# A change to a kernel

A Trainium2 kernel in Tile. Each change is traced through the code before it is run; then its result is given, and at the end why.

## The inputs

From the reference program:

~~~python
D_MODEL = 1024
BATCH = 1
SEQ = 256
DEPTH = 2
CTX_LEN = 256
GRID_W = 64
GLA_HEADS = 4
GLA_KEY = D_MODEL // 2
GLA_VAL = D_MODEL
GLA_DK = GLA_KEY // GLA_HEADS
GLA_DV = GLA_VAL // GLA_HEADS
GLA_GATE_RANK = 16
GLA_TAU = 16.0
GLA_CHUNK = 64
MLA_HEADS = D_MODEL // 128
MLA_Q_RANK = 3 * D_MODEL // 8
MLA_KV_RANK = D_MODEL // 4
MLA_NOPE = 128
MLA_ROPE = 64
MLA_V = 128
MLA_SCALE = (MLA_NOPE + MLA_ROPE) ** -0.5
ROPE_F = MLA_ROPE // 4
ROPE_BASE = 10000.0
Q_BLOCK = 128
CONV_CH = D_MODEL
CONV_WIDTH = 31
D_FF = 128 * ((8 * D_MODEL // 3 + 127) // 128)
FFN_CONV_WIDTH = 3
DN_ALPHA = (2.0 * DEPTH) ** 0.25
DN_BETA = (8.0 * DEPTH) ** -0.25
NORM_EPS = 1e-6
IN_SPLITS = (GLA_KEY, GLA_KEY, GLA_VAL, GLA_VAL, GLA_GATE_RANK, GLA_GATE_RANK,
             MLA_Q_RANK, MLA_KV_RANK, MLA_ROPE, 2 * CONV_CH, 3 * D_MODEL)
N_IN = sum(IN_SPLITS)
kernel_name = 'hybrid_gla_mla_conformer_dit_trunk'
~~~

The reference program's inputs, by name, type and shape:

~~~text
x: float32 [1, 256, 1024]
c: float32 [1, 1024]
ctx: float32 [1, 256, 1024]
c_ctx: float32 [1024]
w_ada: float32 [2, 1024, 6144]
b_ada: float32 [2, 6144]
w_in: float32 [2, 1024, 8928]
b_in: float32 [2, 8928]
gla_wa_f: float32 [2, 16, 512]
gla_ba_f: float32 [2, 512]
gla_wa_b: float32 [2, 16, 512]
gla_ba_b: float32 [2, 512]
gla_norm_g: float32 [2, 1024]
gla_wo: float32 [2, 1024, 1024]
mla_q_norm: float32 [2, 384]
mla_kv_norm: float32 [2, 256]
mla_wuq: float32 [2, 384, 1536]
mla_wukv: float32 [2, 256, 2048]
mla_wo: float32 [2, 1024, 1024]
conv_dw: float32 [2, 31, 1024]
conv_db: float32 [2, 1024]
conv_ln_g: float32 [2, 1024]
conv_ln_b: float32 [2, 1024]
conv_wo: float32 [2, 1024, 1024]
w_out: float32 [2, 1024, 1024]
ln1_g: float32 [2, 1024]
ln1_b: float32 [2, 1024]
ffn_wup: float32 [2, 1024, 5632]
ffn_dw: float32 [2, 3, 5632]
ffn_db: float32 [2, 5632]
ffn_wdown: float32 [2, 2816, 1024]
ln2_g: float32 [2, 1024]
ln2_b: float32 [2, 1024]
~~~

## The kernel

This version passes the check below. Parts that the changes do not touch are left out, as marked.

~~~python
from contextlib import ExitStack, contextmanager, nullcontext
import numpy as np
import concourse.bass as bass
import concourse.tile as tile
from concourse import mybir
F32 = mybir.dt.float32
F32R = mybir.dt.float32r
U8 = mybir.dt.uint8
AF = mybir.ActivationFunctionType
ALU = mybir.AluOpType
AX = mybir.AxisListType
P = 128
L = 2
CTX = 256
T = 512
NCOL = 63
NF = 22
ALPHA = (2.0 * L) ** 0.25
EPS = 1e-6
TAU = 16.0
MSCALE = 192.0 ** -0.5
C_FB, C_K, C_Q, C_CQ, C_CKV, C_KR, C_CONV, C_R, C_GATE = 0, 1, 5, 9, 12, 14, 15, 31, 39
_o = 0
VO = {}
for _n, _w in (("b_in", NCOL), ("b_ada", 48), ("gng", 8), ("qn", 3), ("kvn", 2), ("cdw", 248), ("cdb", 8),
               ("clg", 8), ("clb", 8), ("l1g", 8), ("l1b", 8), ("l2g", 8), ("l2b", 8), ("fdw", 132), ("fdb", 44)):
    VO[_n] = _o
    _o += _w
NV = _o
CO = {}
_o = 0
for _n, _w in (("ident", 128), ("ones", 128), ("o1024", 128), ("triF", 128),
               ("triB", 128), ("sF", 128), ("sB", 128), ("perm", 128), ("ropeC", 256), ("ropeS", 256), ("sel", 2),
               ("o16", 2)):
    CO[_n] = _o
    _o += _w
NC_ = _o
def host_consts():
    c = np.zeros((P, NC_), np.float32)
    def put(n, a):
        c[:, CO[n]:CO[n] + a.shape[1]] = a
    i = np.arange(P)
    put("ident", np.eye(P, dtype=np.float32))
    put("ones", np.ones((P, P), np.float32))
    put("o1024", np.full((P, P), 1.0 / 1024, np.float32))
    put("triF", (i[:, None] <= i[None, :]).astype(np.float32) / TAU)
    put("triB", (i[:, None] >= i[None, :]).astype(np.float32) / TAU)
    put("sF", (i[:, None] > i[None, :]).astype(np.float32) / TAU)
    put("sB", (i[:, None] < i[None, :]).astype(np.float32) / TAU)
    pm = np.zeros((P, P), np.float32)
    for o in range(P):
        if (o // 16) % 2 == 0:
            pm[o + 16, o] = -1.0
        else:
            pm[o - 16, o] = 1.0
    put("perm", pm)
    t = np.arange(256)
    inv = np.float32(10000.0) ** (np.float32(-2.0) * np.arange(16, dtype=np.float32) / np.float32(32.0))
    pos = np.stack([t // 64, t % 64]).astype(np.float32)
    ch = np.arange(P) % 64
    ang = pos[ch // 32][:, :] * inv[ch % 16][:, None]
    put("ropeC", np.cos(ang).astype(np.float32))
    put("ropeS", np.sin(ang).astype(np.float32))
    sel = np.zeros((P, 2), np.float32)
    for j in range(4):
        for m in range(2):
            sel[32 * j + m, m] = 1.0
    put("sel", sel)
    put("o16", np.full((P, 2), 1.0 / TAU, np.float32))
    m = np.zeros((P, 7, P), np.float32)
    for li, s in enumerate((64, 32, 16, 8, 4, 2, 1)):
        m[:, li] = (i[:, None] // (2 * s) == i[None, :] // (2 * s)) & (i[:, None] // s != i[None, :] // s)
    return c, m
def host_pack(inp):
    f = {k: np.asarray(v) for k, v in inp.items()}
    out = {}
    x = np.concatenate([f["ctx"][0], f["x"][0]], 0)
    out["xT"] = x.T.reshape(8, P, T)
    cc = np.stack([f["c_ctx"], f["c"][0]], -1)
    out["cT"] = cc.reshape(8, P, 2).transpose(1, 0, 2)
    def cols(w, fill):
        z = lambda n, v=0.0: np.full(w.shape[:-1] + (n,), v, np.float32)
        sl = lambda a, b: w[..., a:b]
        fb = [sl(3072, 3088), z(1, fill), z(15), sl(3088, 3104), z(1, fill), z(15)]
        parts = fb + fb
        parts += [sl(512, 1024), sl(0, 512), sl(3104, 3488), sl(3488, 3744), sl(3744, 3808), sl(3744, 3808)]
        for i in range(8):
            parts += [sl(3808 + i * P, 3808 + (i + 1) * P), sl(4832 + i * P, 4832 + (i + 1) * P)]
        parts += [sl(2048, 3072), sl(5856, 8928)]
        return np.concatenate(parts, -1)
    def blocked(w):
        l, k, n = w.shape
        return w.reshape(l, k // P, P, n // P, P).transpose(0, 3, 2, 1, 4).reshape(l, n // P, P, k)
    def fm(v):
        return v.reshape(L, -1, P).transpose(0, 2, 1)
# ... lines 96 to 99 left out
    up = f["ffn_wup"].reshape(L, 1024, 2, NF, P).transpose(0, 1, 3, 2, 4).reshape(L, 1024, 2 * NF * P)
    out["w_up"] = blocked(up)
    out["w_down"] = blocked(f["ffn_wdown"])
    uq = f["mla_wuq"].reshape(L, 3, P, 4, 2, 192)
    uq = np.concatenate([uq[..., 0, :P], uq[..., 1, :P], uq[..., 0, P:], uq[..., 1, P:]], -1)
    out["w_uq"] = uq.reshape(L, 3, P, 4, 3, P).transpose(0, 3, 2, 4, 1, 5).reshape(L, 4, P, 1152)
    kv = f["mla_wukv"].reshape(L, 2, P, 4, 2, 2, P)
    kn = kv[..., 0, :].transpose(0, 3, 2, 4, 1, 5).reshape(L, 4, P, 512)
    vv = kv[..., 1, :].transpose(0, 3, 2, 1, 4, 5).reshape(L, 4, P, 512)
    out["w_ukv"] = np.concatenate([kn, vv], -1)
    wa = np.zeros((L, P, 512), np.float32)
    for r0 in (0, 64):
        wa[:, r0:r0 + 16] = f["gla_wa_f"]
        wa[:, r0 + 16] = f["gla_ba_f"]
        wa[:, r0 + 32:r0 + 48] = f["gla_wa_b"]
        wa[:, r0 + 48] = f["gla_ba_b"]
    out["wa"] = wa
    out["v_b"] = f["b_in"][:, None, 1024:2048]
    vec = np.zeros((L, P, NV), np.float32)
    def put(n, a):
        vec[:, :, VO[n]:VO[n] + a.shape[2]] = a
    put("b_in", fm(cols(f["b_in"], 1.0)))
    put("b_ada", fm(f["b_ada"]))
    put("gng", fm(f["gla_norm_g"]))
    put("qn", fm(f["mla_q_norm"]))
    put("kvn", fm(f["mla_kv_norm"]))
    put("cdw", f["conv_dw"].reshape(L, 31, 8, P).transpose(0, 3, 2, 1).reshape(L, P, 248))
    put("cdb", fm(f["conv_db"]))
    put("clg", fm(f["conv_ln_g"]))
    put("clb", fm(f["conv_ln_b"]))
    put("l1g", fm(f["ln1_g"]))
    put("l1b", fm(f["ln1_b"]))
    put("l2g", fm(f["ln2_g"]))
    put("l2b", fm(f["ln2_b"]))
    put("fdw", f["ffn_dw"].reshape(L, 3, 2, NF, P).transpose(0, 4, 3, 2, 1).reshape(L, P, 132))
    put("fdb", f["ffn_db"].reshape(L, 2, NF, P).transpose(0, 3, 2, 1).reshape(L, P, 44))
    out["vec"] = vec
    out["cst"], out["lmask"] = host_consts()
    return {k: np.ascontiguousarray(v) for k, v in out.items()}
class Nul:
    shape = (P, T)
    def __getattr__(self, n):
        return self
    def __call__(self, *a, **k):
        return self
    def __getitem__(self, i):
        return self
    def __enter__(self):
        return self
    def __exit__(self, *a):
        return False
class Trunk:
    PFD, PFS = 3, 2
    BOOST = 400
    LATER = 600
    RC = (1.0, 2.4, 1.8)
    def __init__(self, tc, a, out, ctx, plan, dbg=None):
        self.a, self.out = a, out
        self.dbg = dbg or {}
        self.cnt = 0
        self.bg, self.inbg = [], False
        self.plan, self.noted, self.nul = plan, [], Nul()
        if plan is None:
            self.tc = self.nc = self.cp = self.vp = self.wr = self.wh = self.wl = self.sp = self.bp = self.hp = self.nul
            self.stp = self.sm = self.pg = self.pm = self.dp = self.a = self.out = self.nul
            self.dbg = {}
            return
        self.nc, self.tc = tc.nc, tc
        self.wi, self.wnext, self.wraw, self.wready = 0, [0, 0], {}, {}
        pool = lambda name, bufs, **k: ctx.enter_context(tc.tile_pool(name=name, bufs=bufs, **k))
        self.cp = pool("cp", 1)
        self.vp = pool("vp", 2)
        self.wr = pool("wr", 4)
        self.wh = pool("wh", 3)
        self.wl = pool("wl", 3)
        self.sp = pool("sp", 13)
        self.bp = pool("bp", 28)
        self.hp = pool("hp", 2)
        self.stp = pool("stp", 6)
        self.sm = pool("sm", 8)
        self.pg = pool("pg", 2, space=bass.MemoryType.PSUM)
        self.pm = pool("pm", 6, space=bass.MemoryType.PSUM)
        self.dp = pool("dp", 1, space=bass.MemoryType.DRAM)
    def nm(self, s):
        self.cnt += 1
        return f"{s}{self.cnt}"
    def s(self, n="s", dt=F32):
        return self.sp.tile([P, T], dt, tag="s", name=self.nm(n))
    def d(self, n="d", dt=F32):
        return self.bp.tile([P, 2, T], dt, tag="d", name=self.nm(n))
    def psg(self):
        return self.pg.tile([P, T], F32, tag="g", name=self.nm("pg"))
    def psm(self):
        return self.pm.tile([P, T], F32, tag="m", name=self.nm("pm"))
    def small(self, w):
        return self.sm.tile([P, w], F32, tag=f"sm{w}", name=self.nm("sm"))
    def dump(self, name, ap):
        if name in self.dbg:
            self.nc.sync.dma_start(self.dbg[name], ap)
    def vec(self, n, i=0, w=1):
        o = VO[n] + i
        return self.v[:, o:o + w]
    def c(self, n):
        w = {"ropeC": 256, "ropeS": 256, "sel": 2, "o16": 2}.get(n, 128)
        return self.cst[:, CO[n]:CO[n] + w]
    def wload(self, *key, raw=False):
        if self.plan is None:
            self.noted.append(key + (raw,))
            return self.nul, self.nul
        i = self.wi
        assert self.plan[i] == key + (raw,)
        self.wi += 1
        while self.wnext[0] <= min(i + self.PFD, len(self.plan) - 1):
            self.wfetch(self.wnext[0])
            self.wnext[0] += 1
        while self.wnext[1] <= min(i + self.PFS, len(self.plan) - 1):
            self.wsplit(self.wnext[1])
            self.wnext[1] += 1
        return self.wready.pop(i)
    def wfetch(self, i):
        *key, c0, n, raw = self.plan[i]
        src = self.a[key[0]]
        for k in key[1:]:
            src = src[k]
        t = self.wr.tile([P, 1024], F32, tag="wr", name=self.nm("wr"))
        self.nc.sync.dma_start(t[:, :n], src[:, c0:c0 + n])
        self.wraw[i] = t
    def first(self):
        return self.tc.high_priority(self.BOOST)
    @contextmanager
    def later(self):
        if self.plan is None:
            yield
            return
        p = self.tc.cur_priority
        self.tc.cur_priority = p + self.LATER
        yield
        self.tc.cur_priority = p + (self.tc.cur_priority - p - self.LATER)
    def wsplit(self, i):
        nc = self.nc
        *key, c0, n, raw = self.plan[i]
        t = self.wraw.pop(i)
        if raw:
            self.wready[i] = t, None
            return
        hi = self.wh.tile([P, 1024], F32R, tag="wh", name=self.nm("wh"))
        lo = self.wl.tile([P, 1024], F32R, tag="wl", name=self.nm("wl"))
        with self.first():
            nc.scalar.copy(hi[:, :n], t[:, :n])
            nc.vector.tensor_tensor(lo[:, :n], t[:, :n], hi[:, :n].bitcast(F32), ALU.subtract)
        self.wready[i] = hi, lo
    def mm3(self, ps, pairs):
        n = len(pairs)
        for i, (wh, wl, xh, xl) in enumerate(pairs):
            self.nc.tensor.matmul(ps, wh, xh, start=(i == 0), stop=False)
            self.nc.tensor.matmul(ps, wh, xl, start=False, stop=False)
            self.nc.tensor.matmul(ps, wl, xh, start=False, stop=(i == n - 1))
    def split(self, src, n, bias=None, names="x"):
        nc = self.nc
        w = self.d(names, F32R)
        hi, lo = w[:, 0, :], w[:, 1, :]
        nc.scalar.copy(hi[:, :n], src)
        nc.vector.tensor_tensor(lo[:, :n], src, hi[:, :n].bitcast(F32), ALU.subtract)
        return hi, lo
    def proj(self, col, c0, n):
        self.tick()
        wh, wl = self.wload("w_in", self.l, col, 0, 1024)
        ps = self.psg()
        self.mm3(ps[:, :n], [(wh[:, k * P:(k + 1) * P], wl[:, k * P:(k + 1) * P],
                              self.xh[k][:, c0:c0 + n], self.xl[k][:, c0:c0 + n]) for k in range(8)])
        return ps[:, :n]
    def square(self, which, m, yh, yl, n):
        self.tick()
        wh, wl = self.wload("w_sq", self.l, which, m, 0, 1024)
        ps = self.psg()
        self.mm3(ps[:, :n], [(wh[:, k * P:(k + 1) * P], wl[:, k * P:(k + 1) * P],
                              yh[k][:, :n], yl[k][:, :n]) for k in range(8)])
        return ps[:, :n]
    def sumsq(self, ps, x, i, last):
        nc = self.nc
        n = x.shape[-1]
        q = self.s("sq")
        nc.scalar.activation(q[:, :n], x, AF.Square)
        nc.tensor.matmul(ps[:, :n], self.c("ones"), q[:, :n], start=(i == 0), stop=last)
    def rstd(self, ps, nf, n):
        nc = self.nc
        nb = n // P
        dg = self.s("dg")
        idb = self.c("ident").unsqueeze(1).to_broadcast([P, nb, P])
        dg3 = dg[:, :n].rearrange("p (b t) -> p b t", t=P)
        nc.vector.tensor_tensor(dg3, ps[:, :n].rearrange("p (b t) -> p b t", t=P), idb, ALU.mult)
        va = self.small(4)
        nc.vector.tensor_reduce(va[:, :nb], dg3, AX.X, ALU.add)
        nc.vector.tensor_scalar(va[:, :nb], va[:, :nb], 1.0 / nf, EPS, ALU.mult, ALU.add)
        rs = self.small(4)
        nc.gpsimd.tensor_tensor(rs[:, :nb], va[:, :nb], self.mhalf[:, :nb], ALU.pow)
        nc.vector.tensor_tensor(dg3, idb, rs[:, :nb].unsqueeze(2).to_broadcast([P, nb, P]), ALU.mult)
        ps2 = self.psm()
        nc.tensor.matmul(ps2[:, :n], self.c("ones"), dg[:, :n], start=True, stop=True)
        return ps2[:, :n]
    def centre(self, r, n):
        nc = self.nc
        acc = self.s("macc")
        nc.vector.tensor_tensor(acc[:, :n], r[0][:, :n], r[1][:, :n], ALU.add)
        for i in range(2, 8):
            nc.vector.tensor_tensor(acc[:, :n], acc[:, :n], r[i][:, :n], ALU.add)
        ps = self.psm()
        nc.tensor.matmul(ps[:, :n], self.c("o1024"), acc[:, :n], start=True, stop=True)
        pv = self.psm()
        for i in range(8):
# ... lines 310 to 312 left out
    def ada_bg(self, l, blocks, mod):
        nc = self.nc
        for b in blocks:
            pa = self.psm()
            for q in range(4):
                raw = self.wload("w_ada", l, b, q, 0, 1024, raw=True)[0]
                for x in range(2):
                    k = 2 * q + x
                    j = k % 4
                    nc.tensor.matmul(pa[32 * j:32 * j + 32, :], self.sc[:, k, :], raw[:, x * T:(x + 1) * T],
                                     start=(k < 4), stop=(k >= 4))
                if q < 3:
                    yield
            self.ada_out(l, b, mod, pa)
            yield
    def ada_out(self, l, b, mod, pa):
        nc = self.nc
        av = self.s("av")
        nc.scalar.copy(av, pa)
        pt = self.psm()
        for i in range(4):
            nc.tensor.transpose(pt[:, i * P:(i + 1) * P], av[:, i * P:(i + 1) * P], self.c("ident"))
        p4 = pt.rearrange("p (i j m) -> p i j m", j=4, m=32)[:, :, :, 0:2].rearrange("p i j m -> p i m j")
        dst = mod[:, b * 4:b * 4 + 4, :]
        nc.vector.tensor_reduce(dst, p4, AX.X, ALU.add)
        ba = self.vecs[l][:, VO["b_ada"] + b * 4:VO["b_ada"] + b * 4 + 4].unsqueeze(2).to_broadcast([P, 4, 2])
        nc.vector.scalar_tensor_tensor(dst, dst, 1.0 if b // 2 in (1, 4) else 0.0, ba, ALU.add, ALU.add)
    def newmod(self):
        return self.vp.tile([P, 48, 2], F32, tag="mod", name=self.nm("mod"))
# ... lines 342 to 355 left out
    def finish(self, gen):
        self.inbg = True
        for _ in gen:
            pass
        self.inbg = False
    def modulate(self, x, i, base, ns):
        nc = self.nc
        xm = self.s("xm")
        n = 256 * ns
        for s in range(ns):
            st = s if ns == 2 else 1
            h = slice(s * 256, s * 256 + 256)
            nc.vector.tensor_scalar(xm[:, h], x[:, h], self.mod[:, (base + 1) * 8 + i, st:st + 1],
                                    self.mod[:, base * 8 + i, st:st + 1], ALU.mult, ALU.add)
        return self.split(xm[:, :n], n, names="xm")
# ... lines 371 to 394 left out
    def lsb(self, d, b):
        h, t = b
        return self.ls[t][:, d, h * P:(h + 1) * P]
# ... lines 398 to 459 left out
    def state(self, old, el, kd, v):
        nc = self.nc
        ps = self.psm()
        nc.tensor.matmul(ps[:, :256], kd, v, start=True, stop=True)
        st = self.stp.tile([P, 256], F32, tag="st", name=self.nm("st"))
        if old is None:
            nc.scalar.copy(st, ps[:, :256])
        else:
            nc.vector.scalar_tensor_tensor(st, old, el, ps[:, :256], ALU.mult, ALU.add)
        return st
    def values(self, h):
        nc = self.nc
        w = [self.wload("w_v", self.l, h, c * 1024, 1024) for c in range(2)]
        v = self.d("v")
        for half in range(2):
            ps = self.psg()
            for t in range(2):
                tt = half * 2 + t
                self.mm3(ps[:, t * 256:(t + 1) * 256],
                         [(self.xh[k][:, tt * P:(tt + 1) * P], self.xl[k][:, tt * P:(tt + 1) * P],
                           w[k // 4][0][:, (k % 4) * 256:(k % 4 + 1) * 256],
                           w[k // 4][1][:, (k % 4) * 256:(k % 4 + 1) * 256]) for k in range(8)])
            with self.first():
                nc.vector.tensor_tensor(
                    v[:, half, :].rearrange("p (t e) -> p t e", t=2), ps.rearrange("p (t e) -> p t e", t=2),
                    self.vb[:, h // 2, (h % 2) * 256:(h % 2 + 1) * 256].unsqueeze(1).to_broadcast([P, 2, 256]), ALU.add)
        return [v[:, t // 2, (t % 2) * 256:(t % 2 + 1) * 256] for t in range(4)]
    def qscaled(self, out, ps, h):
        self.nc.vector.tensor_scalar(out, ps, self.vec("b_in", C_Q + h), 128.0 ** -0.5, ALU.add, ALU.mult)
    def gla_proj(self, heads):
# ... lines 490 to 508 left out
        for h in heads:
            ys[h] = self.d("y")
            for e in range(2):
                ps = self.proj(C_R + 2 * h + e, T - n, n)
                with self.first():
                    nc.scalar.activation(ys[h][:, e, :n], ps, AF.Silu, bias=self.vec("b_in", C_R + 2 * h + e))
        return kq, kc, vs, ys
    def gla_unit(self, heads, kq, kc, vs, ys):
        nc = self.nc
        l1 = self.last
        if l1:
            blocks = [(h, t) for h in heads for t in (2, 3)]
            cblocks = [(h, t) for h in heads for t in (0, 1)]
        else:
            blocks = [(heads[0], t) for t in range(4)]
        S = {}
        att, qe, ec = self.inside(kq, blocks)
        kd = self.kdecay(kq[:, 0, :], blocks)
        col = {b: i for i, b in enumerate(blocks)}
        kdb = lambda d, b: kd[:, d, col[b] * P:(col[b] + 1) * P]
        elb = lambda d, b: ec[:, d, col[b] * P + (P - 1) * (1 - d):col[b] * P + (P - 1) * (1 - d) + 1]
        if l1:
            ckd = self.kdecay(kc, cblocks)
            pe = self.psm()
            for d in range(2):
                for i, b in enumerate(cblocks):
                    nc.tensor.matmul(pe[:, 4 * d + i:4 * d + i + 1], self.lsb(d, b), self.c("o16")[:, :1],
                                     start=True, stop=True)
            ce = self.small(8)
            nc.scalar.activation(ce, pe[:, :8], AF.Exp)
            ccol = {b: i for i, b in enumerate(cblocks)}
        for h in heads:
            for d, order in ((0, (0, 1, 2)), (1, (1, 0, 3))):
                st = None
                nxt = {0: (1, 2, 3), 1: (0, 3, 2)}[d]
                for t, to in zip(order, nxt):
                    b = (h, t)
                    if l1 and t < 2:
                        st = self.state(st, ce[:, 4 * d + ccol[b]:4 * d + ccol[b] + 1],
                                        ckd[:, d, ccol[b] * P:(ccol[b] + 1) * P], vs[h][t])
                    else:
                        st = self.state(st, elb(d, b), kdb(d, b), vs[h][t])
                    S[d, h, to] = st
        pos = []
        for e in range(2):
            po = self.psm()
            es = slice(e * P, (e + 1) * P)
            for i, (h, t) in enumerate(blocks):
                cs = slice(i * P, (i + 1) * P)
                prs = [(vs[h][t][:, es], att[:, cs])]
                for d in range(2):
                    if (d, h, t) in S:
                        prs.append((S[d, h, t][:, es], qe[:, d, cs]))
                for j, (a, b) in enumerate(prs):
                    nc.tensor.matmul(po[:, cs], a, b, start=(j == 0), stop=(j == len(prs) - 1))
            pos.append(po)
        ob = self.d("o")
        pq = self.psm()
# ... lines 567 to 569 left out
        rs = self.rstd(pq, 256, T)
        nh = len(heads)
        w = T // nh
        for i, h in enumerate(heads):
            cs = slice(i * w, (i + 1) * w)
            y = ys[h]
            for e in range(2):
                nc.vector.scalar_tensor_tensor(ob[:, e, cs], ob[:, e, cs], self.vec("gng", 2 * h + e), rs[:, cs],
                                               ALU.mult, ALU.mult)
                nc.vector.tensor_tensor(y[:, e, :w], y[:, e, :w], ob[:, e, cs], ALU.mult)
                self.gy.append(y[:, e, :w])
    def conv_bg(self):
        nc = self.nc
        ns = 1 if self.last else 2
        n = 256 * ns
        v3 = lambda ap: ap.rearrange("p (s t) -> p s t", s=ns)
        for pair in range(4):
            tiles = (2 * pair, 2 * pair + 1)
            hs, cvs = [], []
            for i in tiles:
                ps = self.proj(C_CONV + 2 * i + 1, T - n, n)
                sg = self.s("sg")
                with self.first():
                    nc.scalar.activation(sg[:, :n], ps, AF.Sigmoid, bias=self.vec("b_in", C_CONV + 2 * i + 1))
                h = self.hp.tile([P, 2, 286], F32, tag=f"h{i % 2}", name=self.nm("h"))
                nc.vector.memset(h[:, :, 0:15], 0.0)
                nc.vector.memset(h[:, :, 271:286], 0.0)
                ps = self.proj(C_CONV + 2 * i, T - n, n)
                with self.first():
                    nc.vector.scalar_tensor_tensor(h[:, :ns, 15:271], v3(ps), self.vec("b_in", C_CONV + 2 * i),
                                                   v3(sg[:, :n]), ALU.add, ALU.mult)
                cv = self.s("cv")
                nc.scalar.activation(v3(cv[:, :n]), h[:, :ns, 0:256], AF.Identity,
                                     scale=self.vec("cdw", i * 31), bias=self.vec("cdb", i))
                hs.append(h)
                cvs.append(cv)
            yield
            for tap in range(1, 31):
                for i, h, cv in zip(tiles, hs, cvs):
                  with self.later():
                    nc.vector.scalar_tensor_tensor(v3(cv[:, :n]), h[:, :ns, tap:tap + 256],
                                                   self.vec("cdw", i * 31 + tap), v3(cv[:, :n]), ALU.mult, ALU.add)
                yield
            for i, cv in zip(tiles, cvs):
                self.cv[i] = self.dp.tile([P, T], F32, tag=self.nm("cvd"), name=self.nm("cvd"))
                nc.sync.dma_start(self.cv[i][:, :n], cv[:, :n])
    def conv_norm(self, n):
        nc = self.nc
        cv = []
        for i in range(8):
            if i % 2 == 0:
                pr = self.d("cvr")
            nc.sync.dma_start(pr[:, i % 2, :n], self.cv[i][:, :n])
            cv.append(pr[:, i % 2, :n])
        rs = self.centre(cv, n)
        yh, yl = [], []
        for i in range(8):
            t = cv[i]
            nc.vector.scalar_tensor_tensor(t[:, :n], t[:, :n], self.vec("clg", i), rs, ALU.mult, ALU.mult)
            nc.scalar.activation(t[:, :n], t[:, :n], AF.Silu, bias=self.vec("clb", i))
            a, b = self.split(t[:, :n], n, names="cy")
            yh.append(a)
            yl.append(b)
        return yh, yl
    def rms(self, col, nt, c0, n, g):
        nc = self.nc
        xs = []
        pq = self.psm()
        for i in range(nt):
            ps = self.proj(col + i, c0, n)
            x = self.s("lr")
            with self.first():
                nc.scalar.activation(x[:, :n], ps, AF.Identity, bias=self.vec("b_in", col + i))
            self.sumsq(pq, x[:, :n], i, i == nt - 1)
            xs.append(x)
        rs = self.rstd(pq, nt * P, n)
        out = []
        for i in range(nt):
            nc.vector.scalar_tensor_tensor(xs[i][:, :n], xs[i][:, :n], self.vec(g, i), rs, ALU.mult, ALU.mult)
            out.append(self.split(xs[i][:, :n], n, names="ln"))
        return out
    def rope(self, x):
        nc = self.nc
        ps = self.psm()
        nc.tensor.matmul(ps[:, :256], self.c("perm"), x, start=True, stop=True)
        t = self.s("rp")
        nc.vector.tensor_tensor(t[:, :256], ps[:, :256], self.c("ropeS"), ALU.mult)
        nc.vector.tensor_tensor(x, x, self.c("ropeC"), ALU.mult)
        nc.vector.tensor_tensor(x, x, t[:, :256], ALU.add)
    def mla_low(self):
        nc = self.nc
        n = 256 if self.last else T
        self.cq = self.rms(C_CQ, 3, T - n, n, "qn")
        self.ckv = self.rms(C_CKV, 2, 0, T, "kvn")
        ps = self.proj(C_KR, 0, T)
        kr = self.s("kr")
        with self.first():
            nc.scalar.activation(kr, ps, AF.Identity, bias=self.vec("b_in", C_KR))
        self.rope(kr[:, 256:])
        self.kr = self.split(kr, T, names="kr")
    def low(self, w, off, nk, x, n):
        self.tick()
        ps = self.psg()
        self.mm3(ps[:, :n], [(w[0][:, off + k * P:off + (k + 1) * P], w[1][:, off + k * P:off + (k + 1) * P],
                              x[k][0][:, :n], x[k][1][:, :n]) for k in range(nk)])
        return ps[:, :n]
    def mla_proj(self, p):
        nc = self.nc
        n = 256 if self.last else T
        w = self.wload("w_uq", self.l, p, 0, 768)
        wr = self.wload("w_uq", self.l, p, 768, 384)
        qn = [self.split(self.low(w, hh * 384, 3, self.cq, n), n, names="qn") for hh in range(2)]
        ps = self.low(wr, 0, 3, self.cq, n)
        qr = self.s("qr")
        with self.first():
            nc.scalar.copy(qr[:, :n], ps)
        self.rope(qr[:, n - 256:n])
# ... lines 687 to 690 left out
        for half in range(2):
            ps = self.psg()
            for t in range(2):
                ts = slice((half * 2 + t) * P, (half * 2 + t + 1) * P)
                self.mm3(ps[:, t * 256:(t + 1) * 256],
                         [(self.ckv[k][0][:, ts], self.ckv[k][1][:, ts],
                           w[0][:, 512 + k * 256:768 + k * 256], w[1][:, 512 + k * 256:768 + k * 256])
                          for k in range(2)])
            vs.append(self.split(ps, T, names="vv"))
        return qn, qr, kn, vs
    def mla_pair(self, p, qn, qr, kn, vs):
        nc = self.nc
        n = 256 if self.last else T
        streams = [1] if self.last else [1, 0]
        pr = {(hh, st): self.softmax(hh, st, qn, qr, kn) for hh in range(2) for st in streams}
        my = self.d("my")
        for hh in range(2):
            po = self.psm()
            for st in streams:
                q0 = 0 if self.last else st * 256
                nk = T if st else 256
# ... lines 712 to 728 left out
            self.my.append(my[:, hh, :n])
    def softmax(self, hh, st, qn, qr, kn):
        nc = self.nc
        q0 = 0 if self.last else st * 256
# ... lines 733 to 755 left out
    def gate_tile(self, i):
        nc = self.nc
        n = 256 if self.last else T
        ps = self.proj(C_GATE + i, T - n, n)
        gt = self.s("gs")
        with self.first():
            nc.scalar.activation(gt[:, :n], ps, AF.Sigmoid, bias=self.vec("b_in", C_GATE + i))
        self.gate[i] = self.dp.tile([P, T], F32, tag=self.nm("gd"), name=self.nm("gd"))
        nc.sync.dma_start(self.gate[i][:, :n], gt[:, :n])
    def merge(self, br, which, yh, yl, n):
        nc = self.nc
        for m in range(8):
# ... lines 768 to 778 left out
            if br < 2:
                self.acc[m] = self.dp.tile([P, T], F32, tag=self.nm("acc"), name=self.nm("acc"))
                nc.sync.dma_start(self.acc[m][:, :n], gt[:, :n])
            else:
                self.acc[m] = self.split(gt[:, :n], n, names="ay")
    def residual(self, ps, m, gate, ns):
        nc = self.nc
        n = 256 * ns
# ... lines 787 to 797 left out
    def norm_out(self, r, g, b, ns, base, final=False, mod=None):
# ... lines 799 to 803 left out
        if not final:
            dst = [self.dp.tile([P, T], F32, tag=f"x{self.nm('d')}", name=self.nm("xd")) for _ in range(8)]
# ... lines 806 to 822 left out
    def mixer(self):
# ... lines 824 to 828 left out
        self.cv, self.acc, self.gy, self.my = [None] * 8, [None] * 8, [], []
# ... lines 830 to 857 left out
        self.merge(2, 2, yh, yl, n)
        ys = self.acc
        r = []
        for m in range(8):
            ps = self.square(3, m, [y[0] for y in ys], [y[1] for y in ys], n)
            r.append(self.residual(ps, m, 2, n // 256))
        self.norm_out(r, "l1g", "l1b", n // 256, 3)
    def ffn(self):
        nc = self.nc
        ns = 1 if self.last else 2
        n = 256 * ns
        v3 = lambda ap: ap.rearrange("p (s t) -> p s t", s=ns)
        hid = []
        for j in range(NF):
            us = []
            for x in range(2):
                col = 2 * j + x
                self.tick()
                wh, wl = self.wload("w_up", self.l, col, 0, 1024)
                ps = self.psm()
                self.mm3(ps[:, :n], [(wh[:, k * P:(k + 1) * P], wl[:, k * P:(k + 1) * P],
                                      self.xh[k][:, :n], self.xl[k][:, :n]) for k in range(8)])
                u = self.s("u")
                nc.scalar.activation(u[:, :n], ps[:, :n], AF.Identity, scale=self.vec("fdw", col * 3 + 1),
                                     bias=self.vec("fdb", col))
                u3, p3 = v3(u[:, :n]), v3(ps[:, :n])
                nc.vector.scalar_tensor_tensor(u3[:, :, 1:], p3[:, :, :255], self.vec("fdw", col * 3), u3[:, :, 1:],
                                               ALU.mult, ALU.add)
                nc.vector.scalar_tensor_tensor(u3[:, :, :255], p3[:, :, 1:], self.vec("fdw", col * 3 + 2),
                                               u3[:, :, :255], ALU.mult, ALU.add)
                us.append(u)
            nc.scalar.activation(us[0][:, :n], us[0][:, :n], AF.Silu)
            nc.vector.tensor_tensor(us[1][:, :n], us[0][:, :n], us[1][:, :n], ALU.mult)
            hid.append(self.split(us[1][:, :n], n, names="hd"))
        r = []
        for m in range(8):
            ps = self.psg()
            prs = []
            for c0, ck in ((0, 8), (8, 8), (16, 6)):
                wh, wl = self.wload("w_down", self.l, m, c0 * P, ck * P)
                prs += [(wh[:, k * P:(k + 1) * P], wl[:, k * P:(k + 1) * P], hid[c0 + k][0][:, :n], hid[c0 + k][1][:, :n])
                        for k in range(ck)]
            self.mm3(ps[:, :n], prs)
            r.append(self.residual(ps[:, :n], m, 5, ns))
        return r
    def run(self):
        nc = self.nc
        self.cst = self.cp.tile([P, NC_], F32, name="cst")
        nc.sync.dma_start(self.cst, self.a["cst"])
        self.lmask = self.cp.tile([P, 7, P], U8, name="lmask")
        lm = self.d("lm").rearrange("p a b -> p (a b)")[:, :7 * P]
        nc.sync.dma_start(lm, self.a["lmask"].rearrange("p a b -> p (a b)"))
        nc.vector.tensor_copy(self.lmask.rearrange("p a b -> p (a b)"), lm)
        self.mhalf = self.cp.tile([P, 4], F32, name="mhalf")
        nc.vector.memset(self.mhalf, -0.5)
        self.sc = self.cp.tile([P, 8, 32], F32, name="sc")
        nc.vector.memset(self.sc, 0.0)
        ct = self.cp.tile([P, 8, 2], F32, name="ct")
        nc.sync.dma_start(ct, self.a["cT"])
        nc.scalar.activation(self.sc[:, :, 0:2], ct, AF.Silu)
        vecs = self.vecs = []
        for l in range(L):
            v = self.vp.tile([P, NV], F32, tag="vec", name=f"vec{l}")
            nc.sync.dma_start(v, self.a["vec"][l])
            vecs.append(v)
        for l in range(L):
            self.l, self.last, self.v = l, l == L - 1, vecs[l]
            if l == 0:
                self.mod = self.newmod()
                self.finish(self.ada_bg(0, (0, 2, 1, 3), self.mod))
                mod1 = self.newmod()
                self.xsrc = [self.a["xT"][i] for i in range(8)]
                self.xh, self.xl = [], []
                for i in range(8):
                    x = self.s("x")
                    nc.sync.dma_start(x, self.a["xT"][i])
                    a, b = self.modulate(x, i, 0, 2)
                    self.xh.append(a)
                    self.xl.append(b)
                self.bg.append([self.ada_bg(0, range(4, 12), self.mod), 0.4, 0.0])
            self.mixer()
            if l == 0:
                self.bg.append([self.ada_bg(1, range(12), mod1), 1.0, 0.0])
            r = self.ffn()
            if self.last:
                self.norm_out(r, "l2g", "l2b", 1, None, final=True)
            else:
                self.norm_out(r, "l2g", "l2b", 2, 0, mod=mod1)
def build(tc, a, out, dbg=None):
    with ExitStack() as ctx:
        first = Trunk(None, None, None, None, None)
        first.run()
        Trunk(tc, a, out, ctx, first.noted, dbg).run()
def kernel(**inputs):
    import concourse.bacc as _bacc
    from concourse.bass_utils import run_bass_kernel_spmd as _run
    nc = _bacc.Bacc("TRN2", target_bir_lowering=False, num_devices=1)
    arrays, aps = {}, {}
    for name, v in host_pack(inputs).items():
        arrays[f"in_{name}_dram"] = v
        aps[name] = nc.dram_tensor(f"in_{name}_dram", v.shape, mybir.dt.from_np(v.dtype), kind="ExternalInput").ap()
    out = nc.dram_tensor("out_0_dram", (8, P, 256), F32, kind="ExternalOutput").ap()
    with tile.TileContext(nc) as tc:
        build(tc, aps, out)
    r = _run(nc, [arrays], core_ids=[0])
    o = r.results[0]["out_0_dram"]
    return np.ascontiguousarray(o.reshape(1024, 256).T[None])
~~~

## The check

Each version is built for the chip and then run in the instruction-level simulator with its race detector on. The run must end, and the outputs must be finite and agree with the reference within bounds. A version can fail by a data race, a semaphore race, a deadlock, NaN or inf, wrong values, a read of memory that it has not written, or a refusal by the build. The simulator fills memory that was never written with NaN and refuses most reads of bytes that still belong to an earlier tile. Tile gives a tile its slot at its first write; tiles of one tag take their slots in the order in which the code first writes them, while other ready work may be reordered; a deadlock over slots is found when the kernel is built. The race detector takes semaphore waits and drains, with what follows from them, as order. Queue order serves between TensorE's matmuls and transposes, except in the row-tile case below; on another engine it does not order a compute instruction's write after an earlier compute instruction's read, whatever the distance. It also counts as data races, when nothing orders them, two engines on one PSUM bank and 32-partition quadrant, reads included; two matmuls from different row tiles of one tiling mode into one bank and quadrant; and two Pool instructions in which different Q7 cores both read or both write the same 16 partitions, the cores being counted from each operand's start partition. A wait on an engine's compute instruction covers its earlier compute instructions. Most reads of SBUF or PSUM bytes last written under another tensor's name are refused, padding included.

## Change 1, to the kernel above

~~~diff
--- before.py
+++ after.py
@@ -1,4 +1,5 @@
-from contextlib import ExitStack, contextmanager, nullcontext
+import heapq
+from contextlib import ExitStack, contextmanager
 import numpy as np
 import concourse.bass as bass
 import concourse.tile as tile
@@ -136,6 +137,220 @@
     out["vec"] = vec
     out["cst"], out["lmask"] = host_consts()
     return {k: np.ascontiguousarray(v) for k, v in out.items()}
+class Op:
+    __slots__ = ("eng", "call", "cost", "prio", "succ", "wait", "ready", "allocs", "tiles", "table", "idx")
+class Order:
+    LAT = {"PE": 0.22, "DVE": 0.12, "ACT": 0.14, "POOL": 0.12, "SP": 2.0}
+    RATE = 330e3
+    def __init__(self, tc):
+        self.tc, self.nc = tc, tc.nc
+        self.ops, self.off = [], 0
+        self.acc, self.tagof, self.cap, self.users = {}, {}, {}, {}
+        for name, eng in (("tensor", "PE"), ("vector", "DVE"), ("scalar", "ACT"), ("gpsimd", "POOL"), ("sync", "SP")):
+            setattr(self, name, Proxy(self, eng, getattr(self.nc, name)))
+    @contextmanager
+    def shifted(self, by):
+        self.off += by
+        yield
+        self.off -= by
+    @staticmethod
+    def box(ap):
+        d = [tuple(x) for x in ap.ap]
+        row = d[0][0]
+        if ap.tensor._space == bass.MemoryType.DRAM or row <= 0:
+            return 0, P, 0, 1 << 30
+        p0, f0 = divmod(ap.offset, row)
+        return p0, p0 + d[0][1], f0, f0 + 1 + sum(st * (n - 1) for st, n in d[1:])
+    def add(self, eng, method, name, args, kw):
+        args = list(args)
+        if name == "matmul":
+            outs, ins = [args[0]], args[1:3]
+        else:
+            outs = [args.pop(0)] if args else [kw["out"]]
+            outs += [kw[k] for k in ("accum_out",) if kw.get(k) is not None]
+            ins = args + [kw[k] for k in ("in_", "bias", "scale") if k in kw]
+            if name == "copy_predicated":
+                ins = ins + outs
+            args = outs[:1] + args
+        ins = [x for x in ins if isinstance(x, bass.AP)]
+        op = Op()
+        op.eng, op.idx, op.call = eng, len(self.ops), (method, args, kw)
+        op.prio = op.idx + self.off
+        op.succ, op.wait, op.ready, op.allocs, op.tiles, op.table = [], 0, 0.0, [], [], None
+        op.cost = self.cost(op, eng, name, outs, ins, args, kw)
+        deps = set()
+        for aps, write in ((ins, False), (outs, True)):
+            for ap in aps:
+                t = ap.tensor
+                if not hasattr(t, "tag_meta"):
+                    continue
+                k = ap.name
+                b = self.box(ap)
+                if k not in self.acc:
+                    self.acc[k] = []
+                    tag = str(t.cap_key)
+                    self.tagof[k], self.cap[tag] = tag, t.tag_meta.bufs
+                    self.users[k] = 0
+                    op.allocs.append(k)
+                hist = self.acc[k]
+                for q in range(len(hist) - 1, -1, -1):
+                    o, w, c = hist[q]
+                    if (write or w) and c[0] < b[1] and b[0] < c[1] and c[2] < b[3] and b[2] < c[3]:
+                        deps.add(o)
+                if write:
+                    hist[:] = [h for h in hist if not (b[0] <= h[2][0] and h[2][1] <= b[1] and b[2] <= h[2][2]
+                                                       and h[2][3] <= b[3])]
+                hist.append((op.idx, write, b))
+                if k not in op.tiles:
+                    op.tiles.append(k)
+                    self.users[k] += 1
+        deps.discard(op.idx)
+        for o in deps:
+            self.ops[o].succ.append(op.idx)
+        op.wait = len(deps)
+        self.ops.append(op)
+    def cost(self, op, eng, name, outs, ins, args, kw):
+        n = 1
+        for ap in outs[:1] + ins[:1]:
+            m = 1
+            for x in ap.shape[1:]:
+                m *= x
+            n = max(n, m)
+        if eng == "PE":
+            n = 1
+            for x in outs[0].shape[1:]:
+                n *= x
+            if name == "transpose":
+                return 0.11
+            if ins[0].dtype == F32R:
+                return n / 2400 + 0.003
+            w = ins[0].shape[-1]
+            if w <= 32:
+                return n / 2400 * 1.15 + 0.01
+            return max(4 * (n / 2400 + 0.003), 0.42 if n < 32 else 0.0)
+        psum = any(getattr(a.tensor, "_space", None) == bass.MemoryType.PSUM for a in outs + ins)
+        ptr = sum(1 for a in ins[1:] if len(a.shape) == 2 and a.shape[1] == 1)
+        if eng == "DVE":
+            if name == "reciprocal":
+                return 0.065 + n * 0.0083
+            if name in ("tensor_scalar", "tensor_copy", "memset") and not psum:
+                return 0.065 + n * 0.00053 + 0.06 * ptr
+            return 0.068 + n * 0.00104 + 0.06 * ptr
+        if eng == "ACT":
+            f = [a for a in list(args) + list(kw.values()) if isinstance(a, AF)]
+            if f and f[0] not in (AF.Copy, AF.Identity, AF.Square, AF.Abs):
+                op.table = {AF.Exp: "e", AF.Ln: "l", AF.Sigmoid: "s", AF.Silu: "u"}[f[0]]
+            return 0.1 + n * 0.000833 + 0.09 * ptr
+        if eng == "POOL":
+            return 0.96
+        return 0.06
+    def emit(self):
+        ops = self.ops
+        order = self.plan()
+        with self.tc.manual_schedule():
+            for i in order:
+                method, args, kw = ops[i].call
+                method(*args, **kw)
+    def plan(self):
+        ops, inf = self.ops, float("inf")
+        queue = {}
+        for op in ops:
+            for k in op.allocs:
+                queue.setdefault(self.tagof[k], []).append((op.idx, k))
+        head = {t: 0 for t in queue}
+        free = {t: [0.0] * self.cap[t] for t in queue}
+        left = dict(self.users)
+        done = {k: 0.0 for k in left}
+        engs = ("PE", "DVE", "ACT", "POOL", "SP")
+        now = {e: 0.0 for e in engs}
+        fut = {e: [] for e in engs}
+        cur = {e: [] for e in engs}
+        held = {}
+        dma = 0.0
+        table = None
+        order = []
+        def offer(op):
+            t = op.ready
+            for k in op.allocs:
+                tag = self.tagof[k]
+                if queue[tag][head[tag]][0] != op.idx or not free[tag]:
+                    held.setdefault(tag, []).append(op)
+                    return
+                t = max(t, free[tag][0])
+            heapq.heappush(fut[op.eng], (t, op.prio, op.idx))
+        def retry(tag):
+            for op in held.pop(tag, ()):
+                offer(op)
+        for op in ops:
+            if op.wait == 0:
+                offer(op)
+        while len(order) < len(ops):
+            best = None
+            for e in engs:
+                f, c, n = fut[e], cur[e], now[e]
+                while f and f[0][0] <= n:
+                    t, p, i = heapq.heappop(f)
+                    heapq.heappush(c, (p, i, t))
+                if c:
+                    s = n
+                elif f:
+                    s = f[0][0]
+                else:
+                    continue
+                if best is None or s < best[0]:
+                    best = (s, e)
+            s, e = best
+            f, c = fut[e], cur[e]
+            while f and f[0][0] <= s:
+                t, p, i = heapq.heappop(f)
+                heapq.heappush(c, (p, i, t))
+            p, i, t = heapq.heappop(c)
+            op = ops[i]
+            ok = all(queue[self.tagof[k]][head[self.tagof[k]]][0] == i and free[self.tagof[k]]
+                     and free[self.tagof[k]][0] <= s for k in op.allocs)
+            if not ok:
+                offer(op)
+                continue
+            for k in op.allocs:
+                heapq.heappop(free[self.tagof[k]])
+                head[self.tagof[k]] += 1
+            cost = op.cost
+            if op.table and op.table != table:
+                cost += 1.3
+                table = op.table
+            end = s + cost
+            now[e] = end
+            if e == "SP":
+                a = [x for x in op.call[1] if isinstance(x, bass.AP)]
+                nb = 4
+                for x in a[0].shape:
+                    nb *= x
+                dma = max(dma, s) + nb / self.RATE
+                end = dma
+            order.append(i)
+            lat = self.LAT[e]
+            for j in op.succ:
+                q = ops[j]
+                q.ready = max(q.ready, end + (lat if q.eng != e or e == "SP" else (0.06 if e != "PE" else 0.0)))
+                q.wait -= 1
+                if q.wait == 0:
+                    offer(q)
+            for k in op.tiles:
+                left[k] -= 1
+                done[k] = max(done[k], end + lat)
+                if left[k] == 0:
+                    heapq.heappush(free[self.tagof[k]], done[k])
+                    retry(self.tagof[k])
+            for k in op.allocs:
+                retry(self.tagof[k])
+        self.end = max(now.values())
+        return order
+class Proxy:
+    def __init__(self, order, eng, real):
+        self.order, self.eng, self.real = order, eng, real
+    def __getattr__(self, name):
+        method = getattr(self.real, name)
+        return lambda *a, **k: self.order.add(self.eng, method, name, a, k)
 class Nul:
     shape = (P, T)
     def __getattr__(self, n):
@@ -160,11 +375,11 @@
         self.bg, self.inbg = [], False
         self.plan, self.noted, self.nul = plan, [], Nul()
         if plan is None:
-            self.tc = self.nc = self.cp = self.vp = self.wr = self.wh = self.wl = self.sp = self.bp = self.hp = self.nul
+            self.nc = self.cp = self.vp = self.wr = self.wh = self.wl = self.sp = self.bp = self.hp = self.nul
             self.stp = self.sm = self.pg = self.pm = self.dp = self.a = self.out = self.nul
             self.dbg = {}
             return
-        self.nc, self.tc = tc.nc, tc
+        self.nc = Order(tc)
         self.wi, self.wnext, self.wraw, self.wready = 0, [0, 0], {}, {}
         pool = lambda name, bufs, **k: ctx.enter_context(tc.tile_pool(name=name, bufs=bufs, **k))
         self.cp = pool("cp", 1)
@@ -225,16 +440,9 @@
         self.nc.sync.dma_start(t[:, :n], src[:, c0:c0 + n])
         self.wraw[i] = t
     def first(self):
-        return self.tc.high_priority(self.BOOST)
-    @contextmanager
+        return self.nc.shifted(-self.BOOST)
     def later(self):
-        if self.plan is None:
-            yield
-            return
-        p = self.tc.cur_priority
-        self.tc.cur_priority = p + self.LATER
-        yield
-        self.tc.cur_priority = p + (self.tc.cur_priority - p - self.LATER)
+        return self.nc.shifted(self.LATER)
     def wsplit(self, i):
         nc = self.nc
         *key, c0, n, raw = self.plan[i]
@@ -606,9 +814,10 @@
             yield
             for tap in range(1, 31):
                 for i, h, cv in zip(tiles, hs, cvs):
-                  with self.later():
-                    nc.vector.scalar_tensor_tensor(v3(cv[:, :n]), h[:, :ns, tap:tap + 256],
-                                                   self.vec("cdw", i * 31 + tap), v3(cv[:, :n]), ALU.mult, ALU.add)
+                    with self.later():
+                        nc.vector.scalar_tensor_tensor(v3(cv[:, :n]), h[:, :ns, tap:tap + 256],
+                                                       self.vec("cdw", i * 31 + tap), v3(cv[:, :n]),
+                                                       ALU.mult, ALU.add)
                 yield
             for i, cv in zip(tiles, cvs):
                 self.cv[i] = self.dp.tile([P, T], F32, tag=self.nm("cvd"), name=self.nm("cvd"))
@@ -947,7 +1156,9 @@
     with ExitStack() as ctx:
         first = Trunk(None, None, None, None, None)
         first.run()
-        Trunk(tc, a, out, ctx, first.noted, dbg).run()
+        trunk = Trunk(tc, a, out, ctx, first.noted, dbg)
+        trunk.run()
+        trunk.nc.emit()
 def kernel(**inputs):
     import concourse.bacc as _bacc
     from concourse.bass_utils import run_bass_kernel_spmd as _run
~~~

### Trace

1. The diff, hunk by hunk.
 - Imports: `heapq` added, `nullcontext` dropped.
 - `Order` and `Proxy`: engine calls are recorded instead of issued, dependencies are found by boxes, and `plan()` list-schedules them under a cost model. `emit()` issues them inside `manual_schedule()`. Every pool tag and PSUM bank is touched.
 - `Trunk.__init__`: `self.nc = Order(tc)`, and `self.tc` is gone.
 - `first`/`later`: priority shifts of -400 and +600 through `shifted`.
 - `conv_bg`: indentation only.
 - `build`: `trunk.nc.emit()` inside the `ExitStack`.

2. Dry pass. With `plan is None`, `self.nc` is `Nul`, so `self.nc.shifted(...)` returns `Nul`, which has `__enter__`/`__exit__`. Printed `Trunk` code no longer uses `self.tc`. Whether a left-out line uses `nullcontext` or `tc` cannot be seen. `emit()` runs before the pools close. This part closes.

3. Operands in `add`. For `nc.scalar.activation(q[:, :n], x, AF.Square)`, `outs=[q]` is popped, `ins` keeps `x`, and `args = outs[:1] + args` restores the call. Keyword `bias` and `scale` are read from `kw`. For matmul, `outs=[args[0]]` and `ins=args[1:3]`; `start` and `stop` stay in `kw`. `tensor_scalar` with AP scalars has them in `args`. `copy_predicated` adds its output as a read. No printed call loses an operand.

4. Boxes in SBUF. `h[:, :, 0:15]` on [P,2,286] gives 0..301 and `h[:, :, 271:286]` gives 271..572; the middle write with ns=2 gives 15..557. Could `hist[:] = [...]`, which drops covered entries, lose an order, since a strided box covers holes? An entry is dropped only if its box lies inside the new one. The same loop has already added a dependency on it, and any later access meeting the old box also meets the new write. Order is transitive. A broadcast has step 0 and adds nothing. The F32R bitcast keeps the element size. This closes on `deps.add(o)`.

5. Slots. Is there a deadlock in `plan`? Each tag's `queue` is in code order, and an op allocates only if `queue[tag][head[tag]][0] == op.idx`. Take the earliest unissued op: all earlier ops are issued, so every tile whose last user lies earlier has been returned by `left[k] == 0`. The op then needs no more slots than code order would. An op put in `held` is offered again by `retry` at a release or at a head move. First accesses stay in code order per tag, as the pools need. Input tensors without `tag_meta` are only read, and DRAM tiles get a whole-tensor box. No cycle appears in the printed lines.

6. PSUM boxes. `box` widens only DRAM: `if ap.tensor._space == bass.MemoryType.DRAM or row <= 0`. A PSUM tile therefore gets a column-exact box. Two matmuls into one bank at disjoint columns get no edge. Is there more shared state in a bank than its columns? The Trainium skill's page on PSUM says that a `first_mm` matmul clears written-bits over the whole 2 KiB bank in the quadrants it writes, and that a second group opened there makes the first group's next matmul overwrite its partial sum, with no error. `start` and `stop` are not consulted in `add`.

7. Which groups share a bank? In `gla_unit`, `po` is one bank. Block i writes `po[:, cs]`, `cs = i*128..(i+1)*128`, with `start=(j == 0)`. In layer 0 the blocks are t=0..3 of one head. The states present are `S[0,h,1..3]` and `S[1,h,0]`, `S[1,h,3]`, `S[1,h,2]`, so there are 2, 3, 3 and 2 matmuls. Block 2 is start with `att`, then `S[0,h,2]`, then `S[1,h,2]`. Block 3's first matmul reads only `vs[h][3]` and `att`, and its box 384..512 does not meet 256..384. It has no dependency on block 2. The tile's slot is taken by block 0's first matmul, and the later ones only need the slot to be held.

8. Does `plan` keep them in order by priority? PE takes the lowest `prio` among ready ops. Within a chain the successor is ready at `end + 0.0` if nothing else is missing, so a group with all inputs ready runs through. If `S[1,h,2]` is late, block 2's third matmul is absent from `cur`, and block 3's start, one index later, is chosen instead. It clears block 2's bits. The `S[1,h,2]` matmul then overwrites `v*att + S0*qe` in columns 256..384.

9. Is lateness realistic? The six state matmuls do not depend on `old`, so PE passes them at about 4*(256/2400+0.003)=0.44 us each. The combine on DVE costs 0.068+0.266+0.06=0.39 plus latency 0.12, after PE latency 0.22. So `S[1,h,2]` comes about 0.73 us after the sixth matmul at best. PE reaches its use after seven matmuls at about 0.225 us, roughly 1.6 us. The margin is about 0.85 us. A weight split on DVE, boosted by 400, costs 0.068+1024*0.00104=1.13 us and cannot be preempted. One landing there uses up the margin. Moreover, if `att` is ready before the states, the `start` matmuls of the later blocks are ready first and run together. The relative readiness of `att` and `kd` lies in `inside` and `kdecay`, which are left out.

10. A second place: `values` writes groups t=0 and t=1 into columns 0..256 and 256..512 of one `psg` bank. Group t=0 uses `w[0]` for k=0..3 and `w[1]` for k=4..7. If the split of `w[1]` is late when PE finishes k=3 (12 matmuls, about 1.3 us), t=1 starts with `w[0]` and clears t=0's bits. Prefetch normally brings `w[1]` in earlier, so this one is rarer. In `mla_proj` each pair of groups shares one weight tile, so it seldom stalls midway.

11. `ada_bg`: quadrants 32j hold separate groups, and cleared bits are per quadrant, so they are independent. `pe` columns are single matmuls with start and stop together; cleared bits leave the data. The transposes here do not accumulate. These close.

12. Cross-engine accesses to one bank: semaphores are still made by the builder from the emitted sequence, so an odd sequence is synchronised rather than raced. No data race follows from the printed lines.

13. Weighing. Recording, slots and boxes hold. What is missing is an edge between accumulation groups in one bank. It hurts only where a later group's first matmul overtakes a stalled earlier one. Eight layer-0 `po` banks, the layer-1 ones and the `values` banks give many chances, and DVE is busy with splits and taps. If it happens on a chip, a partial sum is lost silently: finite values that are off. If every state is ready in time under the cost model, the version passes; the left-out producers keep that open. Forecast: wrong values, with passing the main alternative.

Verdict before the run: it gives wrong values (chance of passing: 36 in 100).

### Result

The version deadlocked.

~~~text
DeadlockException: Deadlock detected!
Tile pg107_206 (needed by I-3416, InstMatmult from kernel.py::253) is waiting for a slot of tag 'g' of pool 'pg' (bufs=2); all of that tag's slots are held by pg106_205, pg92_191.
Tile wr109_208 (needed by I-3450, InstDMACopy from kernel.py::253) is waiting for a slot of tag 'wr' of pool 'wr' (bufs=4); all of that tag's slots are held by wr101_200, wr104_203, wr33_132, wr97_196.
If the tiles on a line above must be live at the same time, raise bufs= for their tag or give some of them another tag.
  line 1171, in kernel: with tile.TileContext(nc) as tc:
~~~

## Trying a fix

The build stops with `pg107_206` waiting at I-3416 while `pg106_205` and `pg92_191` hold both slots; `wr109_208` then waits on four `wr` tiles. Consecutive numbers 106 and 107 are likely the halves of `values`. In `add`, only a tile's first recorded access enters `op.allocs`. The t=1 group writes columns 256..512, disjoint from that access, so no edge leads to it. If the first access waits for a slot, `plan` can issue the t=1 start without any slot check. PE then stops in emitted order before work that would free the slots. `Order` set this off. Every later access needs an edge to the allocating op, in SBUF and for partition-disjoint `ada_bg` writes too. Column-exact PSUM boxes also let groups interleave (steps 6 to 10), so a bank needs one box.

~~~diff
--- before.py
+++ after.py
@@ -146,5 +146,5 @@
         self.tc, self.nc = tc, tc.nc
         self.ops, self.off = [], 0
-        self.acc, self.tagof, self.cap, self.users = {}, {}, {}, {}
+        self.acc, self.tagof, self.cap, self.users, self.born = {}, {}, {}, {}, {}
         for name, eng in (("tensor", "PE"), ("vector", "DVE"), ("scalar", "ACT"), ("gpsimd", "POOL"), ("sync", "SP")):
             setattr(self, name, Proxy(self, eng, getattr(self.nc, name)))
@@ -158,5 +158,5 @@
         d = [tuple(x) for x in ap.ap]
         row = d[0][0]
-        if ap.tensor._space == bass.MemoryType.DRAM or row <= 0:
+        if ap.tensor._space in (bass.MemoryType.DRAM, bass.MemoryType.PSUM) or row <= 0:
             return 0, P, 0, 1 << 30
         p0, f0 = divmod(ap.offset, row)
@@ -193,5 +193,7 @@
                     self.users[k] = 0
                     op.allocs.append(k)
+                    self.born[k] = op.idx
                 hist = self.acc[k]
+                deps.add(self.born[k])
                 for q in range(len(hist) - 1, -1, -1):
                     o, w, c = hist[q]
~~~

With `born`, no access can be planned before its tile's slot is taken, so emitted order matches the slot count. Whole-bank PSUM boxes keep groups in recorded order and their partial sums intact. All new edges point backward, so they form no cycle alone. `values` needs two of the three `wh` tiles and `w_down` all three, and neither waits for a later split. Left-out operands passed by unusual keywords, or another ordering gap, remain the risk. Passing is likely. Chance of passing: 85 in 100.

The patched version passed the check.

The pass confirms that the two changes together end the deadlock; the patched version was not run on a chip. It cures the fault. No run tested either change alone. For a PSUM tile, such as the `pg107_206` of the message, whole-bank boxes by themselves also order every later access after the first recorded write, so the pass does not show which change ended this deadlock; in SBUF only `born` adds that edge. Whole-bank boxes order more than the slots need: `ada_bg`'s independent quadrants, `pe`'s single matmuls and transposes in one bank lose their free order in `plan`. That the halves of `values` were involved stays likely.

## Why change 1 failed

The deciding rule is the check's own: Tile gives a slot at a tile's first write in the emitted order, while `plan()` books it at the access recorded first. `offer` tests slots by looping over `op.allocs`, so an op with an empty list passes with no free slot. Before change 1, Tile ordered the instructions and kept first writes in code order itself.

On a chip. The build stops while the instructions are being ordered, so no program exists and nothing reaches a chip.

The trace in hindsight. Step 5 went wrong: "First accesses stay in code order per tag, as the pools need." It assumed that the op holding `allocs` is the first to touch its tile, and tested only whether `plan` itself stalls. Step 7 repeated this with "the later ones only need the slot to be held"; nothing enforced it. Step 13's "Recording, slots and boxes hold" carried the same error into the verdict. Step 7 had disjoint boxes in hand, but compared block 3 with block 2, not with the allocator.

Step 7 also miscounts: the groups have 2, 2, 3 and 3 matmuls, not 2, 3, 3 and 2. Six therefore precede the `S[1,h,2]` use, about 1.35 us, and step 9's margin is about 0.62 us, not 0.85.

The written-bits hazard of steps 6 to 10 follows from the printed code and the Trainium skill's PSUM page, but no run shows whether it struck. The patched version does not have it: whole-bank boxes keep the writes to a PSUM tile in recorded order.

To carry over. Where a hand-written scheduler books a slot at one recorded access and emits in its own order, check that every other access to that tile is ordered after the booking one, disjoint regions included, or that the slot is booked at whichever write is emitted first. Check also that no group's `start` matmul can fall between the matmuls of another group in the same PSUM bank and quadrant.
